# A change to a kernel

A Trainium2 kernel in Tile. Each change is traced through the code before it is run; then its result is given, and at the end why.

## The inputs

From the reference program:

~~~python
D_MODEL = 1024
BATCH = 1
SEQ = 1024
DEPTH = 1
DEC_BATCH = 8
DEC_SEQ = 8
PAST_LEN = 512
PAGE_SIZE = 128
N_BRANCH = 4
MIX_W = D_MODEL // 4
SB_HEADS = 4
SB_HD = MIX_W // SB_HEADS
SB_BLOCK = 128
SB_BIAS_INIT = -7.0
CONV_W = 3
RW_HD = 64
RW_HEADS = MIX_W // RW_HD
RW_DECAY_LORA = 32
RW_A_LORA = 32
RW_G_LORA = 64
RW_COLS = 3 * MIX_W + RW_DECAY_LORA + RW_A_LORA + RW_G_LORA
RW_GN_EPS = 64e-5
CHUNK = 128
SGU_GROUPS = 4
SGU_GD = MIX_W // SGU_GROUPS
N_MEM = 256
X_HEADS = 4
X_HD = D_MODEL // X_HEADS
D_FF = 4 * D_MODEL
ALPHA = (2 * DEPTH) ** 0.25
BETA = (8 * DEPTH) ** -0.25
LN_EPS = 1e-5
OFF_B = 3 * MIX_W
OFF_C = 6 * MIX_W
OFF_D = OFF_C + RW_COLS
IN_COLS = OFF_D + 2 * MIX_W
kernel_name = 'stickbreak_conv_rwkv7_sgu_hybrid_step'
~~~

The reference program's inputs, by name, type and shape:

~~~text
x_prompt: float32 [1, 1024, 1024]
x_sample: float32 [8, 8, 1024]
mem_prompt: float32 [1, 256, 1024]
cache_k: float32 [1, 40, 128, 4, 64]
cache_v: float32 [1, 40, 128, 4, 64]
page_table: int32 [8, 4]
cache_mem_k: float32 [1, 8, 256, 4, 256]
cache_mem_v: float32 [1, 8, 256, 4, 256]
state_conv: float32 [1, 8, 2, 256]
state_wkv: float32 [1, 8, 4, 64, 64]
state_shift: float32 [1, 8, 896]
w_in: float32 [1, 1024, 2944]
sb_bias: float32 [1, 4]
w_gate: float32 [1, 1024, 4096]
b_gate: float32 [1, 4096]
w_branch: float32 [1, 4, 256, 1024]
w_o: float32 [1, 1024, 1024]
conv_w: float32 [1, 3, 256]
rw_mu: float32 [1, 896]
rw_w0: float32 [1, 256]
rw_w2: float32 [1, 32, 256]
rw_a0: float32 [1, 256]
rw_a2: float32 [1, 32, 256]
rw_g2: float32 [1, 64, 256]
rw_kk: float32 [1, 256]
rw_ka: float32 [1, 256]
rw_rk: float32 [1, 4, 64]
rw_gn_g: float32 [1, 256]
rw_gn_b: float32 [1, 256]
sgu_ln_g: float32 [1, 256]
sgu_ln_b: float32 [1, 256]
sgu_ws: float32 [1, 4, 128, 128]
sgu_b: float32 [1, 4, 128]
w_mq: float32 [1, 1024, 1024]
w_mk: float32 [1, 1024, 1024]
w_mv: float32 [1, 1024, 1024]
w_mo: float32 [1, 1024, 1024]
w_up: float32 [1, 1024, 4096]
w_down: float32 [1, 4096, 1024]
ln1_g: float32 [1, 1024]
ln1_b: float32 [1, 1024]
ln2_g: float32 [1, 1024]
ln2_b: float32 [1, 1024]
ln3_g: float32 [1, 1024]
ln3_b: float32 [1, 1024]
~~~

## The kernel

This version passes the check below. Parts that the changes do not touch are left out, as marked.

~~~python
from contextlib import ExitStack
import numpy as np
import concourse.bass as bass
import concourse.tile as tile
from concourse import mybir
F32 = mybir.dt.float32
F32R = mybir.dt.float32r
I32 = mybir.dt.int32
AF = mybir.ActivationFunctionType
ALU = mybir.AluOpType
AX = mybir.AxisListType
PSUM = bass.MemoryType.PSUM
DRAM = bass.MemoryType.DRAM
T = 1088
NP = 1024
CH = ((0, 384), (384, 384), (768, 320))
DEC = float(np.exp(-0.5))
ALPHA = float(2.0 ** 0.25)
C_BG, C_CONV, C_MU, C_W0, C_A0, C_KK, C_KA, C_RK, C_GNG, C_GNB, C_SB = 0, 32, 38, 45, 47, 49, 51, 53, 55, 57, 59
NVEC = 63
CTEMPS = 7
ABUFS = 5
HR = (slice(0, 64), slice(64, 128))
def sv(a, x):
    return a.rearrange("p (s x) -> p s x", x=x)
class Kern:
    def __init__(self, ctx, tc, I, O, dbg=None):
        self.ctx, self.tc, self.nc, self.I, self.O, self.dbg = ctx, tc, tc.nc, I, O, dbg
        self.wk2 = False
    def pool(self, name, bufs=1, **kw):
        if kw.get("space") is not DRAM:
            kw["reuse_waits"] = "tile"
        return self.tc.tile_pool(name=name, bufs=bufs, **kw)
    def g(self, name, shape=None, pool=None, dtype=F32):
        return (pool or self.gp).tile(shape or [128, 1152], dtype, name=name, tag="g")
    def mm_ps(self, name="mm"):
        self.mmi += 1
        return self.mmp[self.mmi // 2 % len(self.mmp)].tile([128, 512], F32, name=name, tag="mm")
    def wk_ps(self, name="wk", tag="wk"):
        return self.psw.tile([128, 512], F32, name=name, tag=tag, bufs=2 if tag == "wk" and self.wk2 else None)
    def act_tables(self, *after):
        ld = self.nc.scalar.preload_act_table_set("natural_log_exp_and_others")
        for a in after:
            self.tc.add_manual_dep(ld.ins, a.ins.name, mybir.DependencyInfo(mybir.DependencyClass.NoSync, mybir.DependencyReason.DATA),
                                   reason="the functions before it are in another set")
    def split_w(self, src, eng=None, pool=None):
        nc = self.nc
        ph, pl = pool or (self.whi, self.wlo)
        raw = self.wraw.tile([128, 1024], F32, name="wraw", tag="raw")
        nc.sync.dma_start(raw, src)
        hi = ph.tile([128, 1024], F32R, name="whi", tag="hi")
        lo = pl.tile([128, 1024], F32R, name="wlo", tag="lo")
        nc.scalar.copy(hi, raw)
        (eng or self.lo_eng).tensor_sub(lo, raw, hi.bitcast(F32))
        return hi, lo
    def gemm_b(self, ps, n, w, x, kts=8, first=True, last=True):
        nc = self.nc
        steps = []
        for kt in range(kts):
            (wh, wl), (xh, xl) = w(kt), x(kt)
            steps += [(wh, xh), (wh, xl), (wl, xh)]
        for i, (a, b) in enumerate(steps):
            nc.tensor.matmul(ps[:, :n], a, b, start=first and i == 0, stop=last and i == len(steps) - 1)
    def gemm_a(self, ps, n, t, act, w, kts=8):
        nc = self.nc
        steps = []
        for kt in range(kts):
            ah, al = act(kt, t)
            wh, wl = w(kt)
            steps += [(ah, wh), (ah, wl)] if t == 8 else [(ah, wh), (al, wh), (ah, wl)]
        for i, (a, b) in enumerate(steps):
            nc.tensor.matmul(ps[:, :n], a, b, start=i == 0, stop=i == len(steps) - 1)
    @staticmethod
    def chunk_act(hi, lo):
        def f(kt, t):
            c, o = (2, 256) if t == 8 else (t // 3, (t % 3) * 128)
            return hi[c][:, kt, o:o + 128], (None if t == 8 else lo[c][:, kt, o:o + 128])
        return f
    def split_act(self, ps, hi, lo, c, kt, off, n):
        nc = self.nc
        nc.scalar.copy(hi[c][:, kt, off:off + n], ps)
        nc.vector.tensor_sub(lo[c][:, kt, off:off + n], ps, hi[c][:, kt, off:off + n].bitcast(F32))
        e = off + n
        if c == 2 and e == 320:
            nc.vector.tensor_copy(hi[2][:, kt, 320:384], lo[2][:, kt, 256:320].bitcast(F32))
    def run(self):
        tc, nc, I, O = self.tc, self.nc, self.I, self.O
        ctx = self.ctx
        const = ctx.enter_context(self.pool("const"))
        self.dr = ctx.enter_context(self.pool("scratch", space=DRAM))
        self.mmp, self.mmi = [ctx.enter_context(self.pool("psd", 2, space=PSUM))], 0
        self.wraw = ctx.enter_context(self.pool("wraw", 2))
        s_w = ExitStack()
        self.whi = s_w.enter_context(self.pool("whi", 2))
# ... lines 95 to 97 left out
        ident = self.ident = const.tile([128, 128], F32, name="ident")
        vec = self.vec = const.tile([128, NVEC], F32, name="vec")
        eps = self.eps = const.tile([128, 4], F32, name="eps")
        s_x = ExitStack()
        xp = s_x.enter_context(self.pool("xp", side="right"))
        self.xhi = [xp.tile([128, 8, 384], F32R, name=f"xhi{c}") for c in range(3)]
        self.xlo = [xp.tile([128, 8, 384 if c < 2 else 320], F32R, name=f"xlo{c}") for c in range(3)]
        self.xact = self.chunk_act(self.xhi, self.xlo)
        nc.sync.dma_start(vec, I["vec"])
        nc.sync.dma_start(ident, I["ident"])
        nc.vector.memset(eps[:, 0:1], 1e-5)
        nc.vector.memset(eps[:, 1:2], 64e-5)
        nc.vector.memset(eps[:, 2:3], 1.0)
        self.hC = self.dr.tile([128, 7, 1097], F32, name="hC")
        self.hD = self.dr.tile([128, 9, 512], F32, name="hD")
        self.qk = self.dr.tile([4, 128, T], F32, name="qk")
        self.vA = self.dr.tile([2, 128, 1152], F32, name="vA")
        self.br = [self.dr.tile([2, 128, T], F32, name=f"br{i}") for i in range(4)]
        self.mkv = self.dr.tile([2, 128, 2048], F32, name="mkv")
        self.bonus = self.dr.tile([128, 2, T], F32, name="bonus")
        self.x1d = self.dr.tile([9, 128, 1024], F32, name="x1d")
        s_db = ExitStack()
        self.db = s_db.enter_context(self.pool("db", 3))
        s_c = ExitStack()
        self.tp = s_c.enter_context(self.pool("ctemps", 1, side="right"))
        cc = s_c.enter_context(self.pool("cC", side="right"))
        self.psw = s_c.enter_context(self.pool("psc", 1, space=PSUM))
        self.psa = s_c.enter_context(self.pool("psa", 1, space=PSUM))
# ... lines 126 to 134 left out
        self.lo_eng = nc.vector
        s_a = ExitStack()
        dp = s_a.enter_context(self.pool("dD", side="right"))
        self.gp = s_a.enter_context(self.pool("gA", 6, side="right"))
        self.ab = s_a.enter_context(self.pool("aslots", ABUFS, side="right"))
        ca = s_a.enter_context(self.pool("cA", side="right"))
        self.psw = s_a.enter_context(self.pool("psA", 1, space=PSUM))
        self.branch_d(dp)
        self.branch_a(ca)
        with self.pool("memx") as mp:
            self.mem_kv(mp)
        s_a.close()
        s_m = ExitStack()
        self.mp = s_m.enter_context(self.pool("mixp", 16))
        s_pw = ExitStack()
        self.pw = s_pw.enter_context(self.pool("pw", 3))
        self.psw = s_m.enter_context(self.pool("psg", 3, space=PSUM))
        self.lo_eng = nc.vector
        mix = self.gates()
        s_x.close()
        s_pw.close()
        s_act = ExitStack()
        self.ap = s_act.enter_context(self.pool("act", 3, side="right"))
        act = self.split_mix(mix)
        s_m.close()
        s_w.close()
        self.mmp.append(ctx.enter_context(self.pool("psd2", 2, space=PSUM)))
        self.psw = ctx.enter_context(self.pool("psw2", 4, space=PSUM))
        self.rest(act)
        s_act.close()
    def load_x(self, c):
        nc, I = self.nc, self.I
        n = CH[c][1]
        for k in range(8):
            rv = self.ct("xraw").rearrange("p r n -> p (r n)")[:, :n]
            nc.sync.dma_start(rv, I[f"x{c}"][:, k, :])
            nc.scalar.copy(self.xhi[c][:, k, :n], rv)
            nc.vector.tensor_sub(self.xlo[c][:, k, :n], rv, self.xhi[c][:, k, :n].bitcast(F32))
        if c == 2:
            nc.vector.tensor_copy(self.xhi[2][:, :, 320:384], self.xlo[2][:, :, 256:320].bitcast(F32))
    def h_tile(self, src, chunks=(0, 1, 2), w=None):
        hi, lo = w or self.split_w(src)
        for c in chunks:
            c0, n = CH[c]
            ps = self.mm_ps()
            self.gemm_b(ps, n, lambda kt: (hi[:, kt * 128:kt * 128 + 128], lo[:, kt * 128:kt * 128 + 128]),
                        lambda kt: (self.xhi[c][:, kt, :n], self.xlo[c][:, kt, :n]))
            yield c, c0, n, ps
    def h_a(self):
        nc, I, O = self.nc, self.I, self.O
        for m in range(4):
            st = self.g("stA", pool=self.db)
            st8 = self.g("st8", pool=self.db) if m < 2 else None
            for c, c0, n, ps in self.h_tile(I["w_in"][7 + m]):
                nc.scalar.copy(st[:, c0:c0 + n], ps[:, :n])
            if m < 2:
                nc.gpsimd.dma_start(self.qk[m], st[:, :T])
# ... lines 192 to 211 left out
    def sb_chunk(self, ps, w, bias, carry, mask):
        nc = self.nc
        z, e = (self.ab.tile([128, 512], F32, name=x, tag=x) for x in ("z", "e"))
# ... lines 215 to 225 left out
        nc.vector.tensor_tensor_scan(rev, rev, rev, carry if carry is not None else 0.0, op0=ALU.add, op1=ALU.max)
# ... lines 227 to 229 left out
    def transpose_sb(self, blocks):
        nc = self.nc
        dst = self.ab.tile([128, 4, 128], F32, name="wT", tag="wT")
        nb, rows = len(blocks), blocks[0].shape[-1]
        ps = self.psw.tile([128, 512], F32, name="wtp", tag="wtp", bufs=2)
        for j, b in enumerate(blocks):
            nc.tensor.transpose(ps[:rows, j * 128:j * 128 + 128], b, self.ident)
        nc.vector.tensor_copy(dst[:rows, :nb, :], ps[:rows, :nb * 128].rearrange("p (j q) -> p j q", q=128))
        return dst
    def branch_a(self, ca):
        nc, I = self.nc, self.I
        am = ca.tile([128, 387], F32, name="am")
        nc.sync.dma_start(am, I["amask"])
        pt = ca.tile([128, 40], I32, name="pt")
        nc.sync.dma_start(pt, I["page_table"])
        ptf = ca.tile([128, 40], F32, name="ptf")
        nc.vector.tensor_copy(ptf, pt)
        nc.vector.tensor_scalar(ptf[:, 0:32], ptf[:, 0:32], 128.0, am[:, 384:385], op0=ALU.mult, op1=ALU.add)
        nc.vector.tensor_scalar(ptf[:, 32:40], ptf[:, 32:40], 32.0, am[:, 385:386], op0=ALU.mult, op1=ALU.add)
        rows = ca.tile([128, 40], I32, name="rows")
        nc.vector.tensor_copy(rows, ptf)
        pairs, own = [], []
        for pr in range(2):
            qT, kT, v = self.g("qT"), self.g("kT"), self.g("v", [128, 9, 128])
            nc.sync.dma_start(qT[:, :T], self.qk[pr])
            nc.sync.dma_start(kT[:, :T], self.qk[2 + pr])
            nc.sync.dma_start(v.rearrange("p a b -> p (a b)"), self.vA[pr])
            nc.scalar.mul(qT[:, :T], qT[:, :T], 0.125)
            pairs.append((qT, kT, v))
            qb = ca.tile([128, 8, 2, 8], F32, name=f"qb{pr}")
            nc.gpsimd.memset(qb, 0.0)
            for hh in range(2):
                nc.vector.tensor_copy(qb[HR[hh], :, hh, :], sv(qT[HR[hh], NP:T], 8))
            kv = ca.tile([128, 192], F32, name=f"kv{pr}")
            nc.vector.tensor_copy(kv[:, 0:64], kT[:, NP:T])
            nc.vector.tensor_copy(kv[0:64, 64:192], v[0:64, 8, :])
            own.append((qb.rearrange("p s h q -> p (s h q)"), kv))
        zs = self.sample_scores(own, rows)
        for pr in range(2):
            if pr == 1:
                self.sample_a(own, zs, am, rows, ca)
            qT, kT, v = pairs[pr]
            for i4 in range(2):
                yo = self.ab.tile([128, 4, 128], F32, name="yo", tag="yo", bufs=1)
                for i in range(4 * i4, 4 * i4 + 4):
                    n = (i + 1) * 128
                    yps = self.wk_ps("yps", "y")
                    carry = [None, None]
                    for o in range(i // 4 * 512, -1, -512):
                        w = min(512, n - o)
                        zps = [self.psw.tile([128, 512], F32, name="z", tag="z", bufs=2) for _ in range(2)]
                        for hh in range(2):
                            nc.tensor.matmul(zps[hh][:, :w], qT[HR[hh], i * 128:i * 128 + 128], kT[HR[hh], o:o + w], start=True, stop=True)
                        for hh in range(2):
                            wt, S = self.sb_chunk(zps[hh][:, :w], w, self.vec[:, C_SB + 2 * pr + hh:C_SB + 2 * pr + hh + 1], carry[hh],
                                                  (i * 128 - o, 128, am[:, 0:128], am[:, 128:256]) if carry[hh] is None else None)
                            first, carry[hh] = carry[hh] is None, S[:, 0:1]
                            wT = self.transpose_sb([wt[:, j * 128:j * 128 + 128] for j in range(w // 128)])
                            for j in range(w // 128):
                                nc.tensor.matmul(yps[:, HR[hh]], wT[:, j, :], v[:, o // 128 + j, HR[hh]], start=first and hh == 0 and j == 0,
                                                 stop=o == 0 and hh == 1 and j == w // 128 - 1)
                    nc.vector.tensor_copy(yo[:, i % 4, :], yps[:, 0:128])
                yT = self.transpose_sb([yo[:, j, :] for j in range(4)])
                nc.gpsimd.dma_start(self.br[0][pr, :, i4 * 512:i4 * 512 + 512], yT.rearrange("p j q -> p (j q)"))
    def gather(self, t, src, rows, j):
        self.nc.gpsimd.indirect_dma_start(t, None, src, bass.IndirectOffsetOnAxis(ap=rows[:, j:j + 1], axis=0))
    def sample_scores(self, own, rows):
        nc, I = self.nc, self.I
        zs = [self.ab.tile([128, 4, 128], F32, name="zs", tag="zs", bufs=2) for _ in range(2)]
        for s4 in range(2):
            zT = self.psw.tile([128, 2, 4, 64], F32, name="zT", tag="d", bufs=1)
            for s in range(4):
                for j in range(4):
                    kp = self.ab.tile([128, 256], F32, name="kp", tag="kp", bufs=4)
# ... lines 304 to 310 left out
    def sample_a(self, own, zss, am, rows, ca):
        nc, I = self.nc, self.I
        wTs, yps = [], []
        for pr in range(2):
            qb, kv = own[pr]
            zs = zss[pr]
            zp = self.psw.tile([128, 512], F32, name="zp", tag="wtp", bufs=2)
# ... lines 318 to 321 left out
            bias = ca.tile([128, 1], F32, name=f"sbb{pr}")
# ... lines 323 to 329 left out
            if pr == 0:
                ysp = self.psw.tile([128, 512], F32, name="ysp", tag="d", bufs=1)
# ... lines 332 to 334 left out
        for s in range(8):
            vp = self.ab.tile([128, 4, 256], F32, name="vp", tag="vp", bufs=1)
# ... lines 337 to 341 left out
        for pr in range(2):
            yo = self.ab.tile([128, 64], F32, name="yos", tag="yos", bufs=2)
# ... lines 344 to 346 left out
    def branch_b(self):
        nc, I, O, db = self.nc, self.I, self.O, self.db
        for pr in range(2):
# ... lines 350 to 353 left out
            stc = self.sm.tile([128, 16], F32, name="stc", tag="stc")
# ... lines 355 to 365 left out
            cv = self.sm.tile([128, 9, 2], F32, name="cv", tag="cv")
# ... lines 367 to 381 left out
    def h_d(self):
        nc, I = self.nc, self.I
        for half in range(2):
            w = [self.split_w(I["w_d"][half * 2 + j]) for j in range(2)]
            wd = lambda kt: tuple(a[:, (kt % 4) * 256:(kt % 4) * 256 + 256] for a in w[kt // 4])
            for t0 in (0, 4, 8):
# ... lines 388 to 398 left out
                P = 128 if t0 < 8 else 64
                nc.gpsimd.dma_start(self.hD[:P, t0:t0 + nt, half * 256:half * 256 + 256], st[:P, :nt])
    def branch_d(self, dp):
        nc, I, O = self.nc, self.I, self.O
        gb = dp.tile([128, 2, 256], F32, name="sgln")
        nc.sync.dma_start(gb.rearrange("p a b -> p (a b)"), I["sgu_ln"])
        sb = dp.tile([128, 8], F32, name="sgub")
        nc.sync.dma_start(sb, I["sgu_b"])
        ws = dp.tile([128, 4, 128], F32, name="ws")
        nc.sync.dma_start(ws.rearrange("p a b -> p (a b)"), I["sgu_ws"])
        w8 = dp.tile([64, 4, 64], F32, name="ws8")
        nc.sync.dma_start(w8.rearrange("p a b -> p (a b)"), I["sgu_ws8"])
        tm = dp.tile([128, 192], F32, name="tmask")
        nc.sync.dma_start(tm, I["tmask"])
        nc.vector.tensor_mul(ws, ws, tm[:, None, 0:128].to_broadcast([128, 4, 128]))
        nc.vector.tensor_mul(w8, w8, tm[0:64, None, 128:192].to_broadcast([64, 4, 64]))
        for t0, nt in ((0, 4), (4, 4), (8, 1)):
            P, w, b0 = (128, ws, 0) if t0 < 8 else (64, w8, 4)
            u, v = (dp.tile([128, 4, 256], F32, name=x, tag=x) for x in ("du", "dv"))
            last = []
            for hf, d in enumerate((u, v)):
                nc.sync.dma_start(d[:P, :nt], self.hD[:P, t0:t0 + nt, hf * 256:hf * 256 + 256])
                last.append(nc.scalar.activation(d[:P, :nt], d[:P, :nt], AF.Gelu_apprx_tanh))
            self.act_tables(*last)
            for t in range(nt):
                self.layer_norm(v[:P, t, :], P, 256, gb[:P, 0, :], gb[:P, 1, :])
            if t0 == 8:
                nc.gpsimd.dma_start(O["chunk_v"], v[0:64, 0, :])
            for g in range(4):
                e = slice(64 * g, 64 * g + 64)
                ps = self.psw.tile([128, 512], F32, name="dg", tag="d", bufs=1)
                pv = ps[:P, 0:64 * nt].rearrange("p (c e) -> p c e", e=64)
                nc.tensor.matmul(pv, w[:, g, :], v[:P, :nt, e], start=True, stop=True)
                nc.vector.scalar_tensor_tensor(u[:P, :nt, e], pv, sb[:P, b0 + g:b0 + g + 1], u[:P, :nt, e], op0=ALU.add, op1=ALU.mult)
            for pr in range(2):
                ps = self.psw.tile([128, 512], F32, name="dtr", tag="d", bufs=1)
                for j in range(nt):
                    nc.tensor.transpose(ps[:, j * 128:j * 128 + P], u[:P, j, 128 * pr:128 * pr + 128], self.ident[:P, :P])
                n = 512 if nt == 4 else 64
                yT = dp.tile([128, 512], F32, name="yTD", tag="yTD", bufs=2)
                nc.scalar.copy(yT[:, :n], ps[:, :n])
                nc.gpsimd.dma_start(self.br[3][pr, :, t0 * 128:t0 * 128 + n], yT[:, :n])
    def layer_norm(self, d, P, n, g, b):
        nc = self.nc
        ng = (n + 511) // 512
        st = self.sm.tile([128, 2, 6], F32, name="bn", tag="bn")
        for i in range(ng):
            nc.vector.bn_stats(st[:P, i, :], d[:, i * 512:min(n, i * 512 + 512)])
        mv = self.sm.tile([128, 2], F32, name="mv", tag="bnmv")
        nc.vector.bn_aggr(mv[:P], st[:P, :ng, :])
        rs = self.sm.tile([128, 3], F32, name="rs", tag="bnrs")
# ... lines 450 to 455 left out
    def ct(self, name, tag="t"):
        return self.tp.tile([128, 2, 264], F32, name=name, tag=tag, bufs=CTEMPS if tag == "t" else 4)
    def cf(self, name, n, tag="t"):
        return self.ct(name, tag).rearrange("p r n -> p (r n)")[:, :2 * n].rearrange("p (r n) -> p r n", n=n)
    def h_c(self, cc):
        nc, I, O = self.nc, self.I, self.O
        sh0 = cc.tile([128, 56], F32, name="sh0")
        shn = cc.tile([128, 7, 9], F32, name="shn")
        nc.sync.dma_start(sh0, I["shift0"])
        st, w = {}, {}
        def head(m):
            st[m] = t = self.g("stC", pool=self.db)
            nc.vector.memset(t[:, 0:1], 0.0)
            nc.vector.tensor_copy(sv(t[:, 1025:1097], 9)[:, :, 0:1], sh0[:, 8 * m:8 * m + 8].rearrange("p (s x) -> p s x", x=1))
        def part(m, chunks):
            smp = sv(st[m][:, 1025:1097], 9)
            for c, c0, n, ps in self.h_tile(None, chunks, w[m]):
                k = min(n, NP - c0)
                nc.scalar.copy(st[m][:, 1 + c0:1 + c0 + k], ps[:, :k])
                if k < n:
                    nc.scalar.copy(smp[:, :, 1:9], sv(ps[:, k:n], 8))
        def tail(m):
            nc.vector.tensor_copy(shn[:, m, 0:1], st[m][:, 1024:1025])
            nc.vector.tensor_copy(shn[:, m, 1:9].rearrange("p (s x) -> p s x", x=1), sv(st[m][:, 1025:1097], 9)[:, :, 8:9])
            nc.gpsimd.dma_start(self.hC[:, m], st[m][:, :1097])
        order = (6, 2, 3, 0, 1, 4, 5)
# ... lines 482 to 496 left out
    def branch_c(self, cc):
        nc, I, O = self.nc, self.I, self.O
        vec = self.vec
        self.cc = cc
        cm = self.cm = cc.tile([128, 648], F32, name="cmask")
        self.lw = cc.tile([128, 256], F32, name="lw")
        self.smask = cc.tile([128, 320], F32, name="smask")
        self.omu = cc.tile([128, 7], F32, name="omu")
# ... lines 505 to 508 left out
        S = cc.tile([128, 2, 64], F32, name="S", tag="S", bufs=2)
        nc.vector.memset(S, 0.0)
        order = (0, 4, 1, 2, 3)
        TT = self.TT = cc.tile([128, 8, 128], F32, name="TT")
# ... lines 513 to 516 left out
        nxt = self.c_pre(order[1])
        for i, c in enumerate(order):
# ... lines 519 to 523 left out
            if c < 4:
                S = self.c_chain(d, S)
# ... lines 526 to 531 left out
    def c_pre(self, c):
        nc, vec, cc = self.nc, self.vec, self.cc
# ... lines 534 to 536 left out
        V = lambda q, pr: vec[:, q + pr:q + pr + 1]
        flat = lambda a: a.rearrange("p r n -> p (r n)")
        by = lambda a: a.rearrange("p r (s x) -> p (r s) x", x=x)
        d = {"c": c, "n": n, "x": x, "ns": ns}
        def shifted(m, k, name, tag="t"):
            raw, xs = self.ct("raw"), self.cf(name, n, tag)
            nc.sync.dma_start(raw[:, :k, :w], self.hC[:, m:m + k, o:o + w])
            for i in range(k):
                mu, om = vec[:, C_MU + m + i:C_MU + m + i + 1], self.omu[:, m + i:m + i + 1]
                if smp:
                    cur, prev, out = sv(raw[:, i, 0:72], 9)[:, :, 1:9], sv(raw[:, i, 0:72], 9)[:, :, 0:8], sv(xs[:, i], 8)
                else:
                    cur, prev, out = raw[:, i, 1:n + 1], raw[:, i, 0:n], xs[:, i]
                nc.scalar.mul(out, prev, mu)
                nc.vector.scalar_tensor_tensor(out, cur, om, out, op0=ALU.mult, op1=ALU.add)
            return xs
        def headsum(a):
            ps = self.wk_ps("hs")
            nc.tensor.matmul(ps[:, :2 * n].rearrange("p (r n) -> p r n", n=n), self.bones, a, start=True, stop=True)
            return ps[:, :2 * n].rearrange("p (r n) -> p r n", n=n)
        xl = shifted(6, 1, "xl")[:, 0]
        tl = d["tl"] = cc.tile([128, 256], F32, name="tl", tag="tl", bufs=3)
# ... lines 559 to 561 left out
        sg, a = self.cf("sg", n), self.cf("aa", n)
        for rows, dst, b in ((slice(0, 32), sg, C_W0), (slice(32, 64), a, C_A0)):
            ps = self.wk_ps("lo")
# ... lines 565 to 573 left out
        pc = d["pc"] = cc.tile([128, 2, 8], F32, name="pc", tag="pc", bufs=2)
# ... lines 575 to 595 left out
        ps = headsum(rn)
        nc.vector.tensor_scalar(rn, ps, 1e-24, None, op0=ALU.max)
        self.rsqrt(rn, self.cf("rs", n), kk, nc.gpsimd)
        at, bh, kh, v = (self.cf(q, n, "v") for q in ("at", "bh", "kh", "v"))
        rt = flat(cc.tile([128, 2, 256], F32, name="rt", tag="rt", bufs=2))[:, :2 * n].rearrange("p (r n) -> p r n", n=n)
# ... lines 601 to 611 left out
        raw = self.ct("raw")
# ... lines 613 to 621 left out
        ps = headsum(r)
        nc.vector.tensor_mul(r, ps, v)
        c0 = NP if smp else 256 * c
        nc.gpsimd.dma_start(self.bonus[:, :, c0:c0 + n], r)
        d.update(at=at, bh=bh, kh=kh, v=v, rt=rt)
        return d
    def rsqrt(self, s, r, out, eng=None):
        nc = self.nc
        eng = eng or nc.vector
        nc.scalar.activation(r, s, AF.Ln)
        nc.scalar.activation(r, r, AF.Exp, scale=-0.5)
        nc.vector.tensor_mul(s, s, r)
        eng.tensor_mul(out, out, r)
        nc.vector.tensor_mul(s, s, r)
        nc.vector.tensor_scalar(s, s, -0.5, 1.5, op0=ALU.mult, op1=ALU.add)
        nc.vector.tensor_mul(out, out, s)
    def c_blocks(self, d):
# ... lines 639 to 641 left out
        at, bh, kh, rt, v = (d[q] for q in ("at", "bh", "kh", "rt", "v"))
        tok = d["tok"] = cc.tile([128, 4, 4, 128], F32, name="tok", tag="tok", bufs=2)
        Mrb = d["Mrb"] = cc.tile([128, 4, 2, 128], F32, name="Mrb", tag="Mrb", bufs=2)
        U = d["U"] = cc.tile([128, 2, 2, 2, 64], F32, name="U", tag="U", bufs=2)
        Y = d["Y"] = cc.tile([128, 2, 256], F32, name="Y", tag="Y", bufs=2)
        L = d["L"] = cc.tile([128, 4, 2, 128], F32, name="L", tag="L", bufs=2)
# ... lines 648 to 651 left out
        for pr in range(2):
            for b in range(nblk):
# ... lines 654 to 658 left out
                g = self.psw.tile([128, 2, 4, 128], F32, name="gr", tag="gr")
# ... lines 660 to 663 left out
                lm = cc.tile([128, 2, 2, 128], F32, name="lm", tag="lm", bufs=2)
# ... lines 665 to 675 left out
    def c_solve(self, d):
        nc, cc, c = self.nc, self.cc, d["c"]
        L = d["L"]
        Ld = self.dr.tile([4, 8, 32, 32], F32, name="Ld", tag=f"Ld{c}")
        Li = cc.tile([128, 32, 32], F32, name="Li", tag="Li")
        Ti = cc.tile([128, 8, 32], F32, name="Ti", tag="Ti")
        tp = cc.tile([128, 8, 32], F32, name="tpr", tag="tpr")
# ... lines 683 to 697 left out
        Td = self.dr.tile([4, 8, 8, 4, 32], F32, name="Td", tag=f"Td{c}")
        for e in range(4):
            nc.sync.dma_start(Td[:, :, :, e, :].rearrange("q i l t -> (q i) l t"), Ti[32 * e:32 * e + 32])
        TT = self.TT
        for q in range(4):
            nc.sync.dma_start(TT[32 * q:32 * q + 32, :, 32 * q:32 * q + 32], Td[q].rearrange("i l e t -> (l e) i t"))
    def c_uw(self, d):
# ... lines 705 to 707 left out
        TT, U, L = self.TT, d["U"], d["L"]
        WT = d["WT"] = cc.tile([128, 2, 256], F32, name="WT", tag="WT")
        work = [(pr, b, 2 * pr + b, d["tok"][:nb, 2 * pr + b, 0]) for pr in range(2) for b in range(nblk)]
        if not smp:
            for pr, b, pb, atok in work:
# ... lines 713 to 716 left out
                e1 = cc.tile([128, 2, 128], F32, name="e1", tag="e1")
# ... lines 718 to 734 left out
    def c_chain(self, d, S):
# ... lines 736 to 740 left out
        S2 = cc.tile([128, 2, 64], F32, name="S", tag="S", bufs=2)
        nc.vector.tensor_mul(S2, S, pc[:, :, 4:5].to_broadcast([128, 2, 64]))
        S = S2
        for kx in range(4):
            b, q, ts = kx // 2, HR[kx % 2], slice(64 * kx, 64 * kx + 64)
            SA = cc.tile([128, 2, 2, 64], F32, name="SA", tag="SA", bufs=2)
            st = self.psa.tile([128, 2, 512], F32, name="st", tag="st")
# ... lines 748 to 751 left out
            tmp = cc.tile([128, 2, 64], F32, name="tmpS", tag="tmpS", bufs=2)
# ... lines 753 to 759 left out
            S2 = cc.tile([128, 2, 64], F32, name="S", tag="S", bufs=2)
# ... lines 761 to 765 left out
            S = S2
        return S
    def c_sample(self, d):
        nc, I, O, cm, cc = self.nc, self.I, self.O, self.cm, self.cc
        tok, Mrb, U, WT, rt, Y, pc = (d[q] for q in ("tok", "Mrb", "U", "WT", "rt", "Y", "pc"))
        for pr in range(2):
# ... lines 772 to 778 left out
            st = self.psa.tile([128, 2, 512], F32, name="sas", tag="st")
            snp = self.psw.tile([128, 2, 4, 128], F32, name="snp", tag="gr")[:, 0].rearrange("p a b -> p (a b)")
            SA = cc.tile([128, 128], F32, name="SAs", tag="SA", bufs=2)
            for hh in range(2):
                R = HR[hh]
# ... lines 784 to 798 left out
    def c_norm(self, d):
        nc, vec, cc, n = self.nc, self.vec, self.cc, d["n"]
        V = lambda q, pr: vec[:, q + pr:q + pr + 1]
        c0 = NP if d["c"] == 4 else 256 * d["c"]
        Y = d["Y"][:, :, :n]
        q, q2 = (cc.tile([128, 2, 2, 128], F32, name=x, tag="lm", bufs=2).rearrange("p a b c -> p (a b c)")[:, :2 * n]
                 .rearrange("p (r n) -> p r n", n=n) for x in ("gnq", "gnr"))
        bo = cc.tile([128, 2, 256], F32, name="bor", tag="bor")[:, :, :n]
        nc.sync.dma_start(bo, self.bonus[:, :, c0:c0 + n])
        ps = self.wk_ps("gn")
# ... lines 809 to 812 left out
        ps = self.wk_ps("gn")
# ... lines 814 to 820 left out
        ps = self.wk_ps("gt")
# ... lines 822 to 825 left out
    def mem_kv(self, mp):
        nc, I, O = self.nc, self.I, self.O
        mh, ml = [], []
        for j in range(2):
            raw = self.wraw.tile([128, 1024], F32, name="mraw", tag="raw")
            nc.sync.dma_start(raw, I["memT"][j])
            h = mp.tile([128, 4, 256], F32R, name=f"memh{j}")
            l = mp.tile([128, 4, 256], F32R, name=f"meml{j}")
            rv = raw.rearrange("p (k n) -> p k n", n=256)
            nc.scalar.copy(h, rv)
            nc.vector.tensor_sub(l, rv, h.bitcast(F32))
            mh.append(h)
            ml.append(l)
        x = lambda kt: (mh[kt // 4][:, kt % 4, :], ml[kt // 4][:, kt % 4, :])
        for m in range(8):
            hi, lo = self.split_w(I["w_mk"][m])
            ps = self.mm_ps()
            self.gemm_b(ps, 256, lambda kt: (hi[:, kt * 128:kt * 128 + 128], lo[:, kt * 128:kt * 128 + 128]), x)
            st = mp.tile([128, 256], F32, name="mst", tag="mst", bufs=2)
            nc.scalar.copy(st, ps[:, :256])
            for o in (self.mkv[0][:, m * 256:m * 256 + 256], O["mkT"][:, m, :]):
                nc.sync.dma_start(o, st)
        for qd in range(4):
            w = [self.split_w(I["w_mv"][qd, j]) for j in range(2)]
            for t in range(2):
                ps = self.mm_ps()
                tk = slice(t * 128, t * 128 + 128)
                steps = []
                for kt in range(8):
                    wh, wl = (a[:, (kt % 4) * 256:(kt % 4) * 256 + 256] for a in w[kt // 4])
                    xh, xl = x(kt)
                    steps += [(xh[:, tk], wh), (xl[:, tk], wh), (xh[:, tk], wl)]
                for i, (p, q) in enumerate(steps):
                    nc.tensor.matmul(ps[:, :256], p, q, start=i == 0, stop=i == len(steps) - 1)
                st = mp.tile([128, 256], F32, name="mst", tag="mst", bufs=2)
                nc.scalar.copy(st, ps[:, :256])
                for o in (self.mkv[1][:, t * 1024 + qd * 256:t * 1024 + qd * 256 + 256], O["mv"][:, t, qd * 256:qd * 256 + 256]):
                    nc.sync.dma_start(o, st)
    def gates(self):
        nc, I, mp = self.nc, self.I, self.mp
        mix = [self.g("mix", pool=mp) for _ in range(8)]
        order = (3, 1, 2, 0)
        def load(i):
            bh = [self.g("bhi", pool=mp, dtype=F32R) for _ in range(2)]
            bl = [self.g("blo", pool=mp, dtype=F32R) for _ in range(2)]
            for c, (c0, n) in enumerate(CH):
                raw = self.wraw.tile([128, 1024], F32, name="braw", tag="raw")
                rv = raw[:, :2 * n].rearrange("p (k n) -> p k n", n=n)
                nc.sync.dma_start(rv, self.br[i][:, :, c0:c0 + n].rearrange("k p n -> p k n"))
                for k in range(2):
                    nc.scalar.copy(bh[k][:, c0:c0 + n], rv[:, k, :])
                    nc.vector.tensor_sub(bl[k][:, c0:c0 + n], rv[:, k, :], bh[k][:, c0:c0 + n].bitcast(F32))
            return bh, bl, [self.split_p(I["w_br"][i, k]) for k in range(2)]
        nxt = load(order[0])
        for gi, i in enumerate(order):
            bh, bl, pw = nxt
            for m in range(8):
                ms = slice(m * 128, m * 128 + 128)
                hi, lo = self.split_w(I["w_gate"][8 * i + m])
                if m == 4 and gi < 3:
                    nxt = load(order[gi + 1])
                for c, (c0, n) in enumerate(CH):
                    cs = slice(c0, c0 + n)
                    ps = self.mm_ps()
                    self.gemm_b(ps, n, lambda kt: (hi[:, kt * 128:kt * 128 + 128], lo[:, kt * 128:kt * 128 + 128]),
                                lambda kt: (self.xhi[c][:, kt, :n], self.xlo[c][:, kt, :n]))
                    pp = self.wk_ps("pp")
                    self.gemm_b(pp, n, lambda kt: (pw[kt][0][:, ms], pw[kt][1][:, ms]),
                                lambda kt: (bh[kt][:, cs], bl[kt][:, cs]), kts=2)
                    sg = mp.tile([128, 384], F32, name="sg", tag="sg", bufs=3)
                    nc.scalar.activation(sg[:, :n], ps[:, :n], AF.Sigmoid, bias=self.vec[:, 8 * i + m:8 * i + m + 1])
                    if gi == 0:
                        nc.vector.tensor_mul(mix[m][:, cs], sg[:, :n], pp[:, :n])
                    else:
                        nc.vector.tensor_mul(sg[:, :n], sg[:, :n], pp[:, :n])
                        nc.gpsimd.tensor_add(mix[m][:, cs], mix[m][:, cs], sg[:, :n])
        return mix
    def split_p(self, src):
        return self.split_w(src, pool=(self.pw, self.pw))
    def new_act(self):
        hi = [self.ap.tile([128, 8, 384], F32R, name=f"ah{c}", tag="ah") for c in range(3)]
        lo = [self.ap.tile([128, 8, 384], F32R, name=f"al{c}", tag="al") for c in range(3)]
        return hi, lo
    def split_mix(self, mix):
        nc = self.nc
        hi, lo = self.new_act()
        for c, (c0, n) in enumerate(CH):
            for m in range(8):
                src = mix[m][:, c0:c0 + n]
                nc.scalar.copy(hi[c][:, m, :n], src)
                nc.vector.tensor_sub(lo[c][:, m, :n], src, hi[c][:, m, :n].bitcast(F32))
                if c == 2:
                    nc.vector.tensor_copy(hi[2][:, m, 320:384], lo[2][:, m, 256:320].bitcast(F32))
        return hi, lo
    def out_proj(self, act, wsrc, xsrc, lnw, spill=None):
        nc = self.nc
# ... lines 922 to 925 left out
        for half in range(2):
            w = [self.split_w(wsrc[half, j]) for j in range(4)]
            ws = lambda kt: tuple(a[:, (kt % 2) * 512:(kt % 2) * 512 + 512] for a in w[kt // 2])
            hs = slice(half * 512, half * 512 + 512)
            for t in range(9):
                P = 128 if t < 8 else 64
                if half == 0:
                    yt = self.g("yacc", [128, 1024])
                    nc.sync.dma_start(yt[:P], xsrc(t))
                    y.append(yt)
                ps = self.mm_ps()
                self.gemm_a(ps, 512, t, self.chunk_act(*act), ws)
                nc.vector.scalar_tensor_tensor(y[t][:P, hs], y[t][:P, hs], ALPHA, ps[:P], op0=ALU.mult, op1=ALU.add)
                if t == 8:
                    ex = self.sm.tile([64, 512], F32, name="ex8", tag="ex8", bufs=1)
                    nc.scalar.copy(ex, ps[64:128])
                    nc.vector.tensor_add(y[t][:P, hs], y[t][:P, hs], ex)
                if half == 1:
# ... lines 944 to 952 left out
    def norm_rows(self, d, P, g, b):
        nc = self.nc
        st = self.sm.tile([128, 2, 6], F32, name="bn", tag="bn")
        for i in range(2):
            nc.vector.bn_stats(st[:P, i, :], d[:, i * 512:i * 512 + 512])
        mv = self.sm.tile([128, 2], F32, name="mv", tag="bnmv")
        nc.vector.bn_aggr(mv[:P], st[:P])
        rs = self.sm.tile([128, 2], F32, name="rs", tag="bnrs")
# ... lines 961 to 968 left out
    def to_act(self, act, y, t):
        nc = self.nc
        hi, lo = act
        P = 128 if t < 8 else 64
# ... lines 973 to 984 left out
    def softmax(self, ps, name="pT"):
        nc, sm = self.nc, self.pm
        v = ps.rearrange("p (h k) -> p h k", k=256)
        mx = sm.tile([128, 2], F32, name="mx", tag="mx", bufs=2)
        nc.vector.tensor_reduce(mx, v, axis=AX.X, op=ALU.max)
        nc.vector.tensor_scalar(mx, mx, -0.0625, None, op0=ALU.mult)
        p = sm.tile([128, 2, 256], F32, name="p", tag="p", bufs=2)
        su = sm.tile([128, 2], F32, name="su", tag="su", bufs=2)
# ... lines 993 to 1001 left out
        pT = sm.tile([128, 4, 128], F32, name=name, tag=name, bufs=2 if name == "pT" else 1)
        nc.scalar.copy(pT.rearrange("p a b -> p (a b)"), tp)
        return pT
    def rest(self, act):
        nc, I, O, ctx = self.nc, self.I, self.O, self.ctx
# ... lines 1007 to 1013 left out
        mk, mv = pm.tile([128, 8, 256], F32, name="mk"), pm.tile([128, 2, 1024], F32, name="mv")
# ... lines 1015 to 1018 left out
        at = self.new_act()
        sT = self.wk_ps("ssT")
        def sample_keys(hp):
            for s in range(8):
                ck = self.g("ck", [128, 4, 256])
                nc.sync.dma_start(ck.rearrange("p a b -> p (a b)"), I["cmk"][s, hp])
                for h in range(2):
                    for kb in range(2):
                        col = kb * 256 + (2 * hp + h) * 64 + 8 * s
                        for ct in range(2):
                            nc.tensor.matmul(sT[:, col:col + 8], ck[:, 2 * h + ct, kb * 128:kb * 128 + 128],
                                             q[4 * hp + 2 * h + ct][:, NP + 8 * s:NP + 8 * s + 8], start=ct == 0, stop=ct == 1)
        def sample_weights():
            st = self.pm.tile([128, 512], F32, name="sT", tag="p", bufs=2)
            nc.vector.tensor_copy(st, sT)
            sp = self.mm_ps("ssp")
            for kb in range(2):
                for hp in range(2):
                    nc.tensor.transpose(sp[:, hp * 256 + kb * 128:hp * 256 + kb * 128 + 128],
                                        st[:, kb * 256 + hp * 128:kb * 256 + hp * 128 + 128], self.ident)
            return self.softmax(sp, "pTs")
        def sample_values(ov, pT, s):
            cv = [self.g("cvs", [128, 1024]) for _ in range(2)]
            for kb in range(2):
                nc.sync.dma_start(cv[kb], I["cmv"][s, kb])
            for m in range(8):
                h = m // 2
                for kb in range(2):
                    nc.tensor.matmul(ov[:, m * 64 + 8 * s:m * 64 + 8 * s + 8], cv[kb][:, m * 128:m * 128 + 128],
                                     pT[:, (h // 2) * 2 + kb, (h % 2) * 64 + 8 * s:(h % 2) * 64 + 8 * s + 8], start=kb == 0, stop=kb == 1)
# ... lines 1049 to 1058 left out
        def split(ps, n, c, o, ks):
            nc.scalar.copy(at[0][c][:, ks, o:o + n], ps)
            nc.vector.tensor_sub(at[1][c][:, ks, o:o + n], ps, at[0][c][:, ks, o:o + n].bitcast(F32))
# ... lines 1062 to 1087 left out
        for t in range(9):
            P = 128 if t < 8 else 64
            nc.gpsimd.tensor_scalar(y[t][:P], y[t][:P], ALPHA, None, op0=ALU.mult)
        rp = ctx.enter_context(self.pool("rp", 2))
        def up(m, pool):
            h_, l_ = self.g("fh", pool=fp, dtype=F32R), self.g("fl", pool=pool, dtype=F32R)
            hi, lo = self.split_w(I["w_up"][m])
            for c, (c0, n) in enumerate(CH):
# ... lines 1096 to 1098 left out
                r = rp.tile([128, 384], F32, name="r", tag="r")
# ... lines 1100 to 1105 left out
        def down(ms, hl, last=None):
            w = [self.split_w(I["w_down"][m]) for m in ms]
            act = lambda kt, t: tuple(a[:, t * 128:t * 128 + 128] for a in hl[kt])
            for t in (range(9) if not last else (8, *range(8))):
                P = 128 if t < 8 else 64
                for half in range(2):
# ... lines 1112 to 1115 left out
                    if t == 8:
                        ex = self.sm.tile([64, 512], F32, name="ex8", tag="ex8", bufs=1)
# ... lines 1118 to 1126 left out
        gb = [self.ap.tile([128, 1024], F32, name=x, tag="ah" if i else "al") for i, x in enumerate(("lng", "lnb"))]
# ... lines 1128 to 1130 left out
def _ktiles(w, m):
    M = w.shape[1]
    return w.reshape(8, 128, M // m, m).transpose(2, 1, 0, 3)
def _consts():
# ... lines 1135 to 1161 left out
    return {"cmask": cm, "amask": am, "tmask": tm, "smask": np.tile(sm, (128, 1)), "teye": te.reshape(128, 8, 32), "ident": np.eye(128, dtype=f)}
def _prep(a):
    x = np.concatenate([a["x_prompt"][0], a["x_sample"].reshape(64, 1024)])
    xT = x.T.reshape(8, 128, T).transpose(1, 0, 2)
    d = dict(_consts())
    for c, (c0, n) in enumerate(CH):
        d[f"x{c}"] = xT[:, :, c0:c0 + n]
    d["xtok"] = x
# ... lines 1170 to 1175 left out
    d["w_d"] = quarter(w[:, 2432:2944]).reshape(4, 128, 1024)
    d["w_gate"] = _ktiles(a["w_gate"][0], 128).reshape(32, 128, 1024)
    d["w_br"] = a["w_branch"][0].reshape(4, 2, 128, 1024)
    d["w_o"], d["w_mo"] = half(a["w_o"][0]), half(a["w_mo"][0])
# ... lines 1180 to 1188 left out
    d["page_table"] = np.concatenate([np.tile(pt.reshape(1, 32), (128, 1)), np.repeat(pt.T, 32, 0)], 1)
# ... lines 1190 to 1193 left out
    rep = lambda v: np.tile(v.reshape(1, -1), (128, 1))
    d["vec"] = np.concatenate([cols(a["b_gate"][0]), cols(a["conv_w"][0]), cols(a["rw_mu"][0]), cols(a["rw_w0"][0]),
                               cols(a["rw_a0"][0]), cols(a["rw_kk"][0]), cols(a["rw_ka"][0]), cols(a["rw_rk"][0]),
                               cols(a["rw_gn_g"][0]), cols(a["rw_gn_b"][0]), rep(a["sb_bias"][0])], 1)
# ... lines 1198 to 1200 left out
    d["sgu_ws"] = ws.transpose(2, 0, 1).reshape(128, 512)
    w8 = np.zeros((8, 8, 4, 8, 8), ws.dtype)
    for n in range(8):
        w8[n, :, :, n, :] = ws[:, :8, :8].transpose(2, 0, 1)
    d["sgu_ws8"] = w8.reshape(64, 256)
    b = a["sgu_b"][0].T
    sb = np.zeros((128, 8), b.dtype)
    sb[:, 0:4] = b
    sb[:64, 4:8] = np.tile(b[:8], (8, 1))
# ... lines 1210 to 1215 left out
_OUTS = {"y": (T, 1024), "kT": (2, 128, T), "v": (2, 128, 1152), "mkT": (128, 8, 256), "mv": (128, 2, 1024), "conv": (2, 128, 18),
# ... lines 1217 to 1224 left out
    pw = o["p_wkv"].reshape(2, 64, 2, 64).transpose(2, 0, 3, 1).reshape(1, 1, 4, 64, 64)
# ... lines 1226 to 1235 left out
def _build(tc, ins, outs):
    with ExitStack() as ctx:
        Kern(ctx, tc, ins, outs).run()
def kernel(**inputs):
    import concourse.bacc as bacc
    from concourse.bass_utils import run_bass_kernel_spmd
    arrays = _prep({k: np.asarray(v) for k, v in inputs.items()})
    nc = bacc.Bacc("TRN2", target_bir_lowering=False, num_devices=1)
    ins = {k: nc.dram_tensor(f"in_{k}", v.shape, mybir.dt.from_np(v.dtype), kind="ExternalInput").ap() for k, v in arrays.items()}
    outs = {k: nc.dram_tensor(f"out_{k}", s, F32, kind="ExternalOutput").ap() for k, s in _OUTS.items()}
    with tile.TileContext(nc) as tc:
        _build(tc, ins, outs)
    r = run_bass_kernel_spmd(nc, [{f"in_{k}": v for k, v in arrays.items()}], core_ids=[0])
    return _post({k: r.results[0][f"out_{k}"] for k in _OUTS})
~~~

## The check

Each version is built for the chip and then run in the instruction-level simulator with its race detector on. The run must end, and the outputs must be finite and agree with the reference within bounds. A version can fail by a data race, a semaphore race, a deadlock, NaN or inf, wrong values, a read of memory that it has not written, or a refusal by the build. The simulator fills memory that was never written with NaN and refuses most reads of bytes that still belong to an earlier tile. Tile gives a tile its slot at its first write; tiles of one tag take their slots in the order in which the code first writes them, while other ready work may be reordered; a deadlock over slots is found when the kernel is built.

## Change 1, to the kernel above

~~~diff
--- before.py
+++ after.py
@@ -20,6 +20,7 @@
 NVEC = 63
 CTEMPS = 7
 ABUFS = 5
+EARLY, LATE = (3,), (1, 2, 0)
 HR = (slice(0, 64), slice(64, 128))
 def sv(a, x):
     return a.rearrange("p (s x) -> p s x", x=x)
@@ -113,6 +114,7 @@
         self.qk = self.dr.tile([4, 128, T], F32, name="qk")
         self.vA = self.dr.tile([2, 128, 1152], F32, name="vA")
         self.br = [self.dr.tile([2, 128, T], F32, name=f"br{i}") for i in range(4)]
+        self.early = {i: self.dr.tile([8, 128, T], F32, name=f"gate{i}") for i in EARLY}
         self.mkv = self.dr.tile([2, 128, 2048], F32, name="mkv")
         self.bonus = self.dr.tile([128, 2, T], F32, name="bonus")
         self.x1d = self.dr.tile([9, 128, 1024], F32, name="x1d")
@@ -134,20 +136,23 @@
         s_db.close()
         self.lo_eng = nc.vector
         s_a = ExitStack()
-        dp = s_a.enter_context(self.pool("dD", side="right"))
         self.gp = s_a.enter_context(self.pool("gA", 6, side="right"))
         self.ab = s_a.enter_context(self.pool("aslots", ABUFS, side="right"))
         ca = s_a.enter_context(self.pool("cA", side="right"))
         self.psw = s_a.enter_context(self.pool("psA", 1, space=PSUM))
-        self.branch_d(dp)
-        self.branch_a(ca)
-        with self.pool("memx") as mp:
+        with self.pool("dD") as dp, self.pool("memx") as mp:
+            self.branch_d(dp)
+            self.branch_a(ca)
             self.mem_kv(mp)
+        with self.pool("early", 4) as ep:
+            self.pw = ep
+            for i in EARLY:
+                self.gate_early(ep, i)
         s_a.close()
         s_m = ExitStack()
         self.mp = s_m.enter_context(self.pool("mixp", 16))
         s_pw = ExitStack()
-        self.pw = s_pw.enter_context(self.pool("pw", 3))
+        self.pw = s_pw.enter_context(self.pool("pw"))
         self.psw = s_m.enter_context(self.pool("psg", 3, space=PSUM))
         self.lo_eng = nc.vector
         mix = self.gates()
@@ -861,47 +866,60 @@
                 nc.scalar.copy(st, ps[:, :256])
                 for o in (self.mkv[1][:, t * 1024 + qd * 256:t * 1024 + qd * 256 + 256], O["mv"][:, t, qd * 256:qd * 256 + 256]):
                     nc.sync.dma_start(o, st)
+    def load_br(self, pool, i):
+        nc = self.nc
+        bh = [self.g("bhi", pool=pool, dtype=F32R) for _ in range(2)]
+        bl = [self.g("blo", pool=pool, dtype=F32R) for _ in range(2)]
+        for c, (c0, n) in enumerate(CH):
+            raw = self.wraw.tile([128, 1024], F32, name="braw", tag="raw")
+            rv = raw[:, :2 * n].rearrange("p (k n) -> p k n", n=n)
+            nc.sync.dma_start(rv, self.br[i][:, :, c0:c0 + n].rearrange("k p n -> p k n"))
+            for k in range(2):
+                nc.scalar.copy(bh[k][:, c0:c0 + n], rv[:, k, :])
+                nc.vector.tensor_sub(bl[k][:, c0:c0 + n], rv[:, k, :], bh[k][:, c0:c0 + n].bitcast(F32))
+        return bh, bl
+    def gate_tile(self, i, m, br, pp_ps, sgp):
+        nc, I = self.nc, self.I
+        bh, bl = br
+        hi, lo = self.split_w(I["w_gate"][8 * i + m])
+        raw = self.pw.tile([128, 256], F32, name="pwr", tag="pwr", bufs=2)
+        nc.sync.dma_start(raw, I["w_br"][i, m])
+        ph = self.pw.tile([128, 256], F32R, name="pwh", tag="pwh", bufs=2)
+        pl = self.pw.tile([128, 256], F32R, name="pwl", tag="pwl", bufs=2)
+        nc.scalar.copy(ph, raw)
+        nc.vector.tensor_sub(pl, raw, ph.bitcast(F32))
+        for c, (c0, n) in enumerate(CH):
+            cs = slice(c0, c0 + n)
+            ps = self.mm_ps()
+            self.gemm_b(ps, n, lambda kt: (hi[:, kt * 128:kt * 128 + 128], lo[:, kt * 128:kt * 128 + 128]),
+                        lambda kt: (self.xhi[c][:, kt, :n], self.xlo[c][:, kt, :n]))
+            pp = pp_ps()
+            self.gemm_b(pp, n, lambda kt: (ph[:, kt * 128:kt * 128 + 128], pl[:, kt * 128:kt * 128 + 128]),
+                        lambda kt: (bh[kt][:, cs], bl[kt][:, cs]), kts=2)
+            sg = sgp.tile([128, 384], F32, name="sg", tag="sg", bufs=3)
+            nc.scalar.activation(sg[:, :n], ps[:, :n], AF.Sigmoid, bias=self.vec[:, 8 * i + m:8 * i + m + 1])
+            nc.vector.tensor_mul(sg[:, :n], sg[:, :n], pp[:, :n])
+            yield cs, sg[:, :n]
+    def gate_early(self, pool, i):
+        br = self.load_br(pool, i)
+        for m in range(8):
+            for cs, p in self.gate_tile(i, m, br, lambda: self.mm_ps("pp"), pool):
+                self.nc.sync.dma_start(self.early[i][m, :, cs], p)
     def gates(self):
         nc, I, mp = self.nc, self.I, self.mp
-        mix = [self.g("mix", pool=mp) for _ in range(8)]
-        order = (3, 1, 2, 0)
-        def load(i):
-            bh = [self.g("bhi", pool=mp, dtype=F32R) for _ in range(2)]
-            bl = [self.g("blo", pool=mp, dtype=F32R) for _ in range(2)]
-            for c, (c0, n) in enumerate(CH):
-                raw = self.wraw.tile([128, 1024], F32, name="braw", tag="raw")
-                rv = raw[:, :2 * n].rearrange("p (k n) -> p k n", n=n)
-                nc.sync.dma_start(rv, self.br[i][:, :, c0:c0 + n].rearrange("k p n -> p k n"))
-                for k in range(2):
-                    nc.scalar.copy(bh[k][:, c0:c0 + n], rv[:, k, :])
-                    nc.vector.tensor_sub(bl[k][:, c0:c0 + n], rv[:, k, :], bh[k][:, c0:c0 + n].bitcast(F32))
-            return bh, bl, [self.split_p(I["w_br"][i, k]) for k in range(2)]
-        nxt = load(order[0])
-        for gi, i in enumerate(order):
-            bh, bl, pw = nxt
+        mix = []
+        for m in range(8):
+            mix.append(self.g("mix", pool=mp))
+            nc.sync.dma_start(mix[m][:, :T], self.early[EARLY[0]][m])
+        nxt = self.load_br(mp, LATE[0])
+        for gi, i in enumerate(LATE):
+            br = nxt
             for m in range(8):
-                ms = slice(m * 128, m * 128 + 128)
-                hi, lo = self.split_w(I["w_gate"][8 * i + m])
-                if m == 4 and gi < 3:
-                    nxt = load(order[gi + 1])
-                for c, (c0, n) in enumerate(CH):
-                    cs = slice(c0, c0 + n)
-                    ps = self.mm_ps()
-                    self.gemm_b(ps, n, lambda kt: (hi[:, kt * 128:kt * 128 + 128], lo[:, kt * 128:kt * 128 + 128]),
-                                lambda kt: (self.xhi[c][:, kt, :n], self.xlo[c][:, kt, :n]))
-                    pp = self.wk_ps("pp")
-                    self.gemm_b(pp, n, lambda kt: (pw[kt][0][:, ms], pw[kt][1][:, ms]),
-                                lambda kt: (bh[kt][:, cs], bl[kt][:, cs]), kts=2)
-                    sg = mp.tile([128, 384], F32, name="sg", tag="sg", bufs=3)
-                    nc.scalar.activation(sg[:, :n], ps[:, :n], AF.Sigmoid, bias=self.vec[:, 8 * i + m:8 * i + m + 1])
-                    if gi == 0:
-                        nc.vector.tensor_mul(mix[m][:, cs], sg[:, :n], pp[:, :n])
-                    else:
-                        nc.vector.tensor_mul(sg[:, :n], sg[:, :n], pp[:, :n])
-                        nc.gpsimd.tensor_add(mix[m][:, cs], mix[m][:, cs], sg[:, :n])
+                if m == 4 and i != LATE[-1]:
+                    nxt = self.load_br(mp, LATE[gi + 1])
+                for cs, p in self.gate_tile(i, m, br, lambda: self.wk_ps("pp"), mp):
+                    nc.gpsimd.tensor_add(mix[m][:, cs], mix[m][:, cs], p)
         return mix
-    def split_p(self, src):
-        return self.split_w(src, pool=(self.pw, self.pw))
     def new_act(self):
         hi = [self.ap.tile([128, 8, 384], F32R, name=f"ah{c}", tag="ah") for c in range(3)]
         lo = [self.ap.tile([128, 8, 384], F32R, name=f"al{c}", tag="al") for c in range(3)]
@@ -1175,7 +1193,7 @@
     d["w_v"] = quarter(w[:, 512:768])[0]
     d["w_d"] = quarter(w[:, 2432:2944]).reshape(4, 128, 1024)
     d["w_gate"] = _ktiles(a["w_gate"][0], 128).reshape(32, 128, 1024)
-    d["w_br"] = a["w_branch"][0].reshape(4, 2, 128, 1024)
+    d["w_br"] = a["w_branch"][0].reshape(4, 2, 128, 8, 128).transpose(0, 3, 2, 1, 4).reshape(4, 8, 128, 256)
     d["w_o"], d["w_mo"] = half(a["w_o"][0]), half(a["w_mo"][0])
     d["w_mq"], d["w_mk"] = (_ktiles(a[k][0], 128).reshape(8, 128, 1024) for k in ("w_mq", "w_mk"))
     d["w_mv"] = quarter(a["w_mv"][0])
~~~

### Trace

1. The diff, hunk by hunk.
 - Constants `EARLY, LATE = (3,), (1, 2, 0)`.
 - DRAM tile `gate3`, [8, 128, 1088] F32, in `self.early`.
 - `run`: pool `dD` moves from the right side to the left, beside `memx`, and both now open before `branch_d`. A new left pool `early` (4 bufs) follows. Pool `pw` goes from 3 bufs to 1.
 - `load_br`, `gate_tile` and `gate_early` are new. Tags: `g`, `raw`, `hi`, `lo`, `pwr`, `pwh`, `pwl`, `sg`, `mm`.
 - `gates`: `mix` is filled by DMA from `early`, and the loop covers branches 1, 2, 0. `split_p` is removed.
 - `_prep`: `w_br` is relaid as (4, 8, 128, 256).

2. The constants. The old order was (3, 1, 2, 0), and `EARLY` then `LATE` gives the same sequence. Each branch appears once, and the additions into `mix` keep their order.

3. The DRAM tile. Does `gate3` share a slot with something? `br0..br3` come from the same one-buffer pool with only a `name`, must live together, and are distinct. `gate3` is a new name used once. Writes are `self.early[i][m, :, cs]` for m = 0..7 and cs = 0:384, 384:768, 768:1088. The read is `self.early[EARLY[0]][m]`, [128, 1088], into `mix[m][:, :T]`. 384+384+320 = 1088, so every byte read is written. Both DMAs are issued from sync. The Trainium skill (DMA: Bandwidth & Descriptors) says one queue does not order a DMA after an earlier DMA whose bytes it reads; only the completion semaphore does. The buffer is a Tile pool tile, so the read-after-write is recorded by tile access and the wait is generated. The race question closes on `self.dr.tile(...)`, not on queue order.

4. SBUF during `s_a`. Does moving `dD` left overflow? `dD` is 2048+32+2048+1024+768+4096+4096+4096 = 18208 B. `memx` is 4 x 4096 + 2 x 1024 = 18432 B.
 The visible rest:
 - `xp`: 36864+34816 = 71680
 - `gA`: 6 x 4608 = 27648
 - `aslots`: z and e 20480, wT 10240, yo 2048, zs 4096, kp 4096, vp 4096, yos 512 = 45568
 - `wraw`: 8192, `whi`: 8192, and `wlo` presumably the same
 - `const` and `cA`: a few KiB

 This comes near 208 KiB, and the creation of `sm` and `wlo` is in omitted lines, so the full total cannot be formed. The comparison can: the old code held `dD` inside `s_a` while `memx` was open, so its peak contained exactly these pools. The new peak is the same set of bytes, only with `dD` counted from the left.

5. SBUF in the `early` pool. Tag `g`: 4 x 4608 = 18432. `pwr`, `pwh`, `pwl`: 3 x 2 x 1024 = 6144. `sg`: 3 x 1536 = 4608. Total 29184 B, opened after `dD` and `memx` (36640 B) have closed. It is below the previous peak by 7456 B.

6. Pool nesting. On the left, `memx` closes before `dD`, then `early` opens and closes, then `mixp` and `pw` open. On the right, cA, aslots and gA sit above `xp` and are closed by `s_a.close()`. `s_pw.close()` removes the top of the left stack before `s_m.close()`. Each side is last-in first-out. Does a tile of `early` overwrite live `dD` or `memx` bytes? Those are Tile pools with `reuse_waits = "tile"`, so reuse waits for the old tiles' releases.

7. Slots in `gate_early`. `load_br` takes two `bhi` and two `blo`: 4 of 4 slots, with one branch only, so no fifth request. Weights for m = 0 take one slot each of `hi`, `lo`, `pwr`, `pwh`, `pwl`; m = 1 the other; m = 2 waits for m = 0's matmuls (`pwr` only for m = 0's copy and subtraction); m = 7 waits for m = 5's. Nothing from m-2 is read later. `sg`: three chunks per m, the fourth tile waits for the first one's store, whose only input is the finished product. No cycle.

8. PSUM in `gate_early`. Both `ps` and `pp` come from `mm_ps`, where `len(self.mmp)` is 1 and `mm` has 2 banks. First chunk: ps in bank 0, pp in bank 1. Second chunk: ps needs bank 0, freed by `nc.scalar.activation`; pp needs bank 1, freed by `nc.vector.tensor_mul`. Both readers depend only on the first chunk. m = 3 and m = 7 repeat this. Could one `start` clear the other group's bits? Each tile is a separate bank, and one group ends before the next begins. The bank total is psd 2 + psA (z 2, y 1, wtp 2, d 1) = 8, with no new tag.

9. Counter parity. `self.mmi` picks the pool pair later, when two pools exist. The old gates made 96 calls; the new code makes 24 x 2 + 72 = 120. The growth of 24 is a multiple of 4, so `mmi // 2 % 2` is unchanged in `rest`.

10. `load_br` contents. Branch 3 is written in `branch_d` by three DMAs per pr covering 0:512, 512:1024 and 1024:1088. `early` reads it after `branch_d` in program order, through Tile-tracked `self.br[3]`. `raw[:, :2*n]` uses at most 768 of 1024 columns. Branches 1, 2, 0 come from the same lines as before; `br[1]` and `br[2]` writers are in omitted lines, and the diff leaves them alone.

11. Weight layout. Old: `pw[kt][:, m*128+j]` = w[i, kt, p, m*128+j]. New: reshape (4,2,128,8,128) indexes [i,k,p,m,j]; transpose(0,3,2,1,4) gives [i,m,p,k,j]; reshape makes column k*128+j. `ph[:, kt*128:kt*128+128]` is then the same matrix. `I["w_br"][i, m]` is [128, 256], matching `pwr`. The product count in `gemm_b` with `kts=2` is again 6.

12. Operand legality. `ph` is F32R written by ScalarE, and `pl` is written by VectorE from SBUF. The multiply takes `sg` from SBUF and `pp` from PSUM, one PSUM input. The gpsimd add takes only SBUF operands, and DMA stores `sg` from SBUF. `raw`, `sg`, `pp` and `mix` are fp32.

13. Slots in `gates`. `mixp` tag `g` has 16: 8 mix, 4 for LATE[0], then 4 for LATE[1] at m = 4 of gi = 0, filling 16. At gi = 1, m = 4, the load reuses branch 1's four slots, last read at gi = 0, m = 7, which precedes it. At gi = 2, `i != LATE[-1]` is false, so no out-of-range index. `br = nxt` keeps the current tiles while `nxt` changes. `pp` again uses `wk_ps`, 3 banks of psg.

14. Activation tables. Sigmoid now sits next to branch A's exponentials and may be interleaved with them. The Trainium skill (ScalarE: Activation LUTs) says a missing function gives wrong results without a fault, but that a back-end pass places a load before every activation needing one. In `branch_d`, `act_tables` orders its preload after the Gelus only; it removes no load that an activation needs. The cost is time.

15. The removed `split_p` and the old `pw` tags `hi`/`lo` have no printed user besides `gates`. Parts of `rest` are omitted and not guessed at. `self.pw` is set to `ep` before `gate_early`, then to the new pool before `gates`.

16. Weighing. No fault is reached. The riskiest new access is the `mix` load from `gate3`, closed by Tile tracking of the `self.dr` tile and full column coverage. The next is the SBUF peak, whose pool set is unchanged. The forecast is that the version builds and matches.

Verdict before the run: it passes the check (chance of passing: 89 in 100).

### Result

The version passed the check.

## Why change 1 passed

A near version deadlocked:

~~~text
DeadlockException: Deadlock detected!
Tile pwh_7628 (needed by I-7630, InstTensorCopy from kernel.py::889) is waiting for a slot of tag 'pwh' (without tag= or offset=, a tile's tag is its name) of pool 'early' (bufs=2); all of that tag's slots are held by pwh_7388, pwh_7508.
Tile pwr_7866 (needed by I-7867, InstDMACopy from kernel.py::886) is waiting for a slot of tag 'pwr' (without tag= or offset=, a tile's tag is its name) of pool 'early' (bufs=2); all of that tag's slots are held by pwr_7626, pwr_7746.
Tile braw_7374 (needed by I-7375, InstDMACopy from kernel.py::876) is waiting for a slot of tag 'raw' of pool 'wraw' (bufs=2); all of that tag's slots are held by braw_7362, braw_7368.
[cut]
~~~

From that version to this one:

~~~diff
--- before.py
+++ after.py
@@ -145,5 +145,5 @@
             self.branch_a(ca)
             self.mem_kv(mp)
-        with self.pool("early") as ep:
+        with self.pool("early", 4) as ep:
             self.pw = ep
             for i in EARLY:
~~~

The easiest place to break is the slot count of tag `g` in the new pool. `load_br` makes two `bhi` and two `blo` tiles through `self.g`. None sets its own `bufs`, so all four take the pool's count. The matmuls of `gate_tile` read all four together until m = 7, so none can be released early. `self.pool("early", 4)` gives four slots, and `gate_early` runs once because `EARLY` is `(3,)`.

The near version wrote `self.pool("early")`, whose default is `bufs=1`. The first `bhi` took the only `g` slot, and the next tile needed a release that comes only after matmuls needing that next tile. The printed message shows the backlog: `braw_7374` waits while `braw_7362` and `braw_7368` hold tag `raw`, which fits the third chunk of `load_br`. `pwh_7628` and `pwr_7866` wait at 2 of 2, because the matmuls that would release earlier weights cannot run. Tags `pwr`, `pwh`, `pwl` and `sg` set their own `bufs`, so the edit changes only `g`. The `g` line is not among those printed, but the two versions differ only in this count, and the slot count shows that one slot cannot hold the four tiles.

The deciding rule, from the code and Tile's slot rule: a pool needs a slot for every tile of one tag that is live together.

The trace in hindsight. The forecast was right. Step 7 decided it: `load_br` "takes two `bhi` and two `blo`: 4 of 4 slots", exactly the count the near version lacked. The recounts hold: `dD` 18208 B, `memx` 18432 B, `early` 29184 B, which is 7456 B below the 36640 B of the two closed pools, and 96 against 120 `mm_ps` calls. Step 4 rested partly on left-out lines for `sm` and `wlo`; the pass settles that the space fits. Step 14's remark on branch A's exponentials rests on left-out `sb_chunk`; the pass shows correct values in the simulator only, and a chip was not run. The message's `pwh` and `pwr` waits do not contradict step 7's two-slot rotation, since they arise only when the `g` tiles cannot be placed.

To carry over. When a change moves tile allocations into a new pool, count the tiles of each tag that must be live at once and compare with the pool's `bufs`, above all for a helper such as `self.g` that puts differently named tiles under one tag and inherits the pool's default.
